# A change to a kernel

A Trainium2 kernel in raw Bass. Each change is traced through the code before it is run; then its result is given, and at the end why.

## The inputs

From the reference program:

~~~python
D_MODEL = 1024
BATCH = 1
SEQ = 256
DEPTH = 2
N_MIXERS = 2
DIFF_HEAD_DIM = 64
DIFF_HEADS = D_MODEL // (2 * DIFF_HEAD_DIM)
MOBA_HEAD_DIM = 64
MOBA_HEADS = D_MODEL // MOBA_HEAD_DIM
MOBA_BLOCK = 256
MOBA_TOPK = 3
Q_BLOCK = 128
MOBA_Q_CHUNK = 16
D_FF = 2816
N_EXPERTS = 8
TOP_K_EXPERTS = 2
D_EXPERT = 3584
NORM_EPS = 1e-6
SUBLN_EPS = 1e-5
N_DIFF_LAYERS = (DEPTH + 1) // 2
N_MOBA_LAYERS = DEPTH // 2
kernel_name = 'hybrid_diffattn_moba_moe_trunk'
_drawn_inputs = setup_inputs
def setup_inputs(seed: int = 0) -> dict:
    key = jax.random.key(seed)
    ks = jax.random.split(key, 18)
    D = D_MODEL
    nrm = jax.random.normal
    return {
        'x': nrm(ks[0], (BATCH, SEQ, D), jnp.float32),
        'norm_mix': 1.0 + 0.02 * nrm(ks[1], (DEPTH, D), jnp.float32),
        'norm_ffn': 1.0 + 0.02 * nrm(ks[2], (DEPTH, D), jnp.float32),
        'diff_w_qkv': nrm(ks[3], (N_DIFF_LAYERS, D, 3 * D), jnp.float32) * D ** -0.5,
        'diff_w_o': nrm(ks[4], (N_DIFF_LAYERS, D, D), jnp.float32) * D ** -0.5,
        'diff_lambda': 0.1 * nrm(ks[5], (N_DIFF_LAYERS, 4, DIFF_HEAD_DIM), jnp.float32),
        'diff_subln': 1.0 + 0.02 * nrm(ks[6], (N_DIFF_LAYERS, 2 * DIFF_HEAD_DIM), jnp.float32),
        'moba_w_qkv': nrm(ks[7], (N_MOBA_LAYERS, D, 3 * D), jnp.float32) * D ** -0.5,
        'moba_w_o': nrm(ks[8], (N_MOBA_LAYERS, D, D), jnp.float32) * D ** -0.5,
        'ffn_w_gate': nrm(ks[9], (N_DIFF_LAYERS, D, D_FF), jnp.float32) * D ** -0.5,
        'ffn_w_up': nrm(ks[10], (N_DIFF_LAYERS, D, D_FF), jnp.float32) * D ** -0.5,
        'ffn_w_down': nrm(ks[11], (N_DIFF_LAYERS, D_FF, D), jnp.float32) * D_FF ** -0.5,
        'moe_router': nrm(ks[12], (N_MOBA_LAYERS, D, N_EXPERTS), jnp.float32) * D ** -0.5,
        'moe_w_gate': nrm(ks[13], (N_MOBA_LAYERS, N_EXPERTS, D, D_EXPERT), jnp.float32) * D ** -0.5,
        'moe_w_up': nrm(ks[14], (N_MOBA_LAYERS, N_EXPERTS, D, D_EXPERT), jnp.float32) * D ** -0.5,
        'moe_w_down': nrm(ks[15], (N_MOBA_LAYERS, N_EXPERTS, D_EXPERT, D), jnp.float32) * D_EXPERT ** -0.5,
        'final_norm': 1.0 + 0.02 * nrm(ks[16], (D,), jnp.float32),
    }
def setup_inputs(seed=0):
    import zlib
    import numpy as np
    out = dict(_drawn_inputs(seed))
    spreads = {}
    factors = {}
    for name, (base, spread) in spreads.items():
        noise = np.random.default_rng([zlib.crc32(name.encode()), seed]).standard_normal(out[name].shape)
        drawn = base * np.exp(spread * noise) if base else spread * noise
        out[name] = __import__('jax').numpy.asarray(drawn.astype(out[name].dtype))
    for name, factor in factors.items():
        out[name] = (out[name] * factor).astype(out[name].dtype)
    return out
~~~

## The kernel

This version passes the check below. Parts that the changes do not touch are left out, as marked.

~~~python
import math
from contextlib import ExitStack
import numpy as np
import concourse.bass as bass
from concourse import mybir
F32 = mybir.dt.float32
F32R = mybir.dt.float32r
I32 = mybir.dt.int32
U32 = mybir.dt.uint32
ALU = mybir.AluOpType
ACT = mybir.ActivationFunctionType
AX = mybir.AxisListType
P = 128
GROUP = 512
RING = 7
HL = 6
AHEAD = 5
GS = 8
# ... lines 19 to 22 left out
def trunk(nc, x, norm_mix, norm_ffn, diff_w_qkv, diff_w_o, diff_lambda, diff_subln, moba_w_qkv, moba_w_o,
          ffn_w_gate, ffn_w_up, ffn_w_down, moe_router, moe_w_gate, moe_w_up, moe_w_down, final_norm, out):
    _, T, D = x.shape
    TB = T // P
    KD = D // P
    FF = ffn_w_gate.shape[2]
    E, DE = moe_w_gate.shape[1], moe_w_gate.shape[3]
    W = 512
# ... lines 31 to 33 left out
    PAIRS = D // P
    UNITS = PAIRS * TB
    EPS, SUB_EPS, SUB = 1e-6, 1e-5, 1.0 - (0.8 - 0.6 * math.exp(0.0))
    LAM_INIT = 0.8 - 0.6 * math.exp(0.0)
# ... lines 38 to 41 left out
    slots = []
    def cols(w, k, c, n):
        return w[0].rearrange("(k p) n -> p k n", p=P)[:, :, c:c + n]
    def rows(w, r, n):
        return w[0][r:r + n, :].rearrange("(g p) n -> p g n", p=P)
# ... lines 47 to 53 stand in the diff
            slots.append((rows(wo, r, W), GS))
        if layer == 0:
# ... lines 56 to 58 left out
            for c in range(NF + 1):
# ... lines 60 to 64 left out
                if c > 0:
                    down_slot[c - 1] = len(slots)
                    slots.append((rows(ffn_w_down, (c - 1) * W, width[c - 1]), width[c - 1] // P * D // GROUP))
# ... lines 68 to 73 stand in the diff
    dve_upto = [n - pool_upto[n] for n in range(NG + 1)]
    item_slots = [("gate", 0), ("up", 0)]
# ... lines 76 to 82 left out
    with ExitStack() as ctx:
        def sb(name, shape, dt=F32, stack=ctx):
            return stack.enter_context(nc.sbuf_tensor(name, shape, dt))
        def sem(name):
            return ctx.enter_context(nc.semaphore(name))
        ring = sb("ring", [P, RING, SLOT])
        whi = sb("whi", [P, HL, GROUP], F32R)
        wlo = sb("wlo", [P, HL, GROUP], F32R)
        xhi = sb("xhi", [P, KD, T], F32R)
        xlo = sb("xlo", [P, KD, T], F32R)
        res = sb("res", [P, TB, D])
        rowbuf = sb("rowbuf", [P, TB, D])
        rt = sb("rt", [P, KD, E])
        expert_no = sb("expert_no", [P, E])
        ident = sb("ident", [P, P])
        ones = sb("ones", [P, P])
        before = sb("before", [P, P])
        slotno = sb("slotno", [P, P])
        gain_rows = sb("gain_rows", [40, P])
        gain_cols = sb("gain_cols", [P, 40])
        small = sb("small", [P, 16])
        ssq = sb("ssq", [P, 5, TB])
        rstd = sb("rstd", [P, 5, TB])
        q_scale = sb("q_scale", [P, 2, PAIRS])
# ... lines 107 to 109 left out
        prob_inv = sb("prob_inv", [P, 2, UNITS, 2])
        mix = sb("mix", [P, UNITS])
        head_ssq = sb("head_ssq", [P, TB, PAIRS])
        head_rstd = sb("head_rstd", [P, TB, PAIRS])
        attn = ExitStack()
        qT = sb("qT", [P, PAIRS, T], F32, attn)
        kT = sb("kT", [P, PAIRS, T], F32, attn)
        val = sb("val", [P, TB, D], F32, attn)
        probs = sb("probs", [P, 2, 2, T], F32, attn)
        lam = probs[:, 0, 0, :].rearrange("p (a d) -> p a d", a=4)
        lam_prod = probs[:, 0, 1, 0:64]
        junk = sb("junk", [P, P], F32, attn)
        probsT = sb("probsT", [P, 2, 4, P], F32, attn)
# ... lines 123 to 125 left out
        gain = hid[:, :, :].rearrange("p b n -> p (b n)")
# ... lines 127 to 156 left out
        extra_f = sb("extra_f", [P, 4])
        extra = sb("extra", [P, 4], I32)
# ... lines 159 to 166 stand in the diff
        hi_done = sem("hi_done")
        lo_dve = sem("lo_dve")
        lo_pool = sem("lo_pool")
        group_used = sem("group_used")
        consts = sem("consts")
        ones_set = sem("ones_set")
        gains_T = sem("gains_T")
        gains_set = sem("gains_set")
        lam_exp = sem("lam_exp")
        lam_dot = sem("lam_dot")
# ... lines 177 to 179 left out
        turn_done = sem("turn_done")
        xhi_done = sem("xhi_done")
        xlo_done = sem("xlo_done")
        qkv_done = sem("qkv_done")
        score_done = sem("score_done")
        min_done = sem("min_done")
        exp_done = sem("exp_done")
        mixed = sem("mixed")
        probT_done = sem("probT_done")
        probT_out = sem("probT_out")
        pv_done = sem("pv_done")
        o_done = sem("o_done")
        o_ssq = sem("o_ssq")
# ... lines 193 to 224 left out
        m_hlo = sem("m_hlo")
# ... lines 226 to 231 stand in the diff
            return ring[:, s % RING, g * GROUP:(g + 1) * GROUP]
        def wait_group(eng, n):
            if by_pool[n]:
                eng.wait_ge(lo_pool, pool_upto[n + 1])
            else:
                eng.wait_ge(lo_dve, dve_upto[n + 1])
# ... lines 238 to 246 left out
        def wait_item_group(eng, i, m):
# ... lines 248 to 250 left out
            else:
# ... lines 252 to 262 stand in the diff
                    sp.wait_ge(lo_pool, pool_upto[n])
                dst = ring[:, s % RING, 0:groups * GROUP].rearrange("p (k n) -> p k n", n=src.shape[2])
                sp.dma_start(dst, src).then_inc(slot_full[s % RING], 16)
# ... lines 266 to 275 left out
            def item(e):
                for j, (kind, c) in enumerate(item_slots):
# ... lines 278 to 280 left out
                    else:
                        w = moe_w_gate if kind == "gate" else moe_w_up
                        src = w[0][e, :, c * W:(c + 1) * W].rearrange("(k p) n -> p k n", p=P)
# ... lines 284 to 293 left out
            for tb in range(TB):
                sp.wait_ge(out_rows, tb + 1)
                sp.dma_start(out[0, tb * P:(tb + 1) * P, :], rowbuf[:, tb, :]).then_inc(stored, 16)
# ... lines 297 to 307 stand in the diff
                    s, g = group_of[m]
                    if g == 0:
                        act.wait_ge(slot_full[s % RING], 16 * (s // RING + 1))
                    if m >= HL:
                        act.wait_ge(group_used, m - HL + 1)
                    nc.scalar.copy(whi[:, m % HL, :], ring_group(s, g)).then_inc(hi_done, 1)
                split[0] = max(split[0], min(n, NG))
            def square_sums(norm, arrived):
                for tb in range(TB):
# ... lines 317 to 336 stand in the diff
                keys = (u % TB + 1) * P
                if u >= 2:
# ... lines 339 to 386 stand in the diff
                square_sums(2 * layer + 1, lambda tb: (res_done, 2 * TB * layer + tb + 1))
                if layer == 0:
                    build(2)
                    for c in range(NF):
                        w = width[c]
                        split_to(first_group[gate_slot[c] + 1] + AHEAD)
                        act.wait_ge(group_used, first_group[gate_slot[c] + 1])
                        nc.scalar.activation(hid[:, :, 0:w], psA[:, :, 0:w], ACT.Silu).then_inc(silu_done, 1)
                        last = down_slot[c - 1] if c else up_slot[c]
# ... lines 396 to 450 left out
        def _(pool):
            links = [0]
            def link(ins):
                links[0] += 1
                ins.then_inc(chain_pool, 1)
                pool.wait_ge(chain_pool, links[0])
# ... lines 457 to 476 left out
            def halve_to(n):
                for m in range(halved[0], min(n, NG)):
                    if by_pool[m]:
                        s, g = group_of[m]
                        pool.wait_ge(hi_done, m + 1)
                        nc.gpsimd.tensor_tensor(wlo[:, m % HL, :], ring_group(s, g), f(whi[:, m % HL, :]),
                                                ALU.subtract).then_inc(lo_pool, 1)
                halved[0] = max(halved[0], min(n, NG))
            def root(norm):
                for tb in range(TB):
                    pool.wait_ge(ssq_done, TB * norm + tb + 1)
                    at = rstd[:, norm, tb:tb + 1]
# ... lines 489 to 496 stand in the diff
                nc.gpsimd.tensor_tensor(at, at, halfneg[:, 0:PAIRS], ALU.pow).then_inc(o_rstd, 1)
            halve_to(first_group[first_slot["ffn", 0]] + HL)
# ... lines 499 to 515 left out
        def _(dve):
            links = [0]
            def link(ins):
                links[0] += 1
                ins.then_inc(chain_dve, 1)
                dve.wait_ge(chain_dve, links[0])
            halved = [0]
            def halve_to(n):
                for m in range(halved[0], min(n, NG)):
                    if not by_pool[m]:
                        s, g = group_of[m]
                        dve.wait_ge(hi_done, m + 1)
# ... lines 528 to 557 stand in the diff
                keys = (u % TB + 1) * P
# ... lines 559 to 565 stand in the diff
                ins.then_inc(min_done, 1)
            def combine(u):
                keys = (u % TB + 1) * P
                dve.wait_ge(exp_done, u + 1)
                link(nc.vector.reciprocal(prob_inv[:, 0, u, :], prob_sum[:, 0, u, :]))
                link(nc.vector.tensor_scalar(mix[:, u:u + 1], prob_sum[:, 0, u, 0:1], prob_inv[:, 0, u, 1:2],
                                             small[:, 4:5], ALU.mult, ALU.mult))
# ... lines 573 to 604 stand in the diff
            for layer in range(2):
                for pair in range(PAIRS):
# ... lines 607 to 654 stand in the diff
                for tb, ps in enumerate((psA, psB)):
# ... lines 656 to 662 stand in the diff
                    halve_to(first_group[up_slot[c] + 1] + AHEAD)
                    dve.wait_ge(silu_done, c + 1)
                    dve.wait_ge(group_used, first_group[up_slot[c] + 1])
                    nc.vector.tensor_tensor(hid[:, :, 0:w], psB[:, :, 0:w], hid[:, :, 0:w], ALU.mult).then_inc(hid_done, 1)
                    last = down_slot[c - 1] if c else up_slot[c]
                    halve_to(first_group[last + 1] + AHEAD)
                    for q in range(w // (2 * P)):
                        dve.wait_ge(hhi_done, 2 * c + q + 1)
                        nc.vector.tensor_tensor(
                            hlo[:, 2 * q:2 * q + 2, :].rearrange("p k t -> p (k t)"), psB[:, q, :],
                            f(hhi[:, 2 * q:2 * q + 2, :]).rearrange("p k t -> p (k t)"), ALU.subtract).then_inc(hlo_done, 1)
                end = first_group[first_slot["qkv", 1]]
                halve_to(end + HL)
# ... lines 676 to 689 stand in the diff
            for tb in range(TB):
# ... lines 691 to 693 left out
            nc.vector.tensor_tensor(wtmp[:, 1, :], top[:, :, 1], top[:, :, 0], ALU.subtract).then_inc(wdiff, 1)
# ... lines 695 to 812 left out
            for tb in range(TB):
                dve.wait_ge(rstd_done, TB * 4 + tb + 1)
                nc.vector.scalar_tensor_tensor(out=rowbuf[:, tb, :], in0=res[:, tb, :], scalar=rstd[:, 4, tb:tb + 1],
                                               in1=gain, op0=ALU.mult, op1=ALU.mult).then_inc(out_rows, 1)
        @block.tensor
        def _(pe):
            mm = nc.tensor.matmul
            def three(ps, xh, xl, wh, wl, start, stop, shared=False):
# ... lines 821 to 829 stand in the diff
                        pe.wait_ge(rows_done, ROWS_BEFORE[b] + q // 2 + 1)
                    for tb in range(TB):
# ... lines 832 to 885 stand in the diff
                n, tb = UNITS * layer + u, u % TB
                if layer == 0:
# ... lines 888 to 948 stand in the diff
                for c in range(NF + 1):
# ... lines 950 to 1072 left out
~~~

## The check

Each version is built for the chip and then run in the instruction-level simulator with its race detector on. The run must end, and the outputs must be finite and agree with the reference within bounds. A version can fail by a data race, a semaphore race, a deadlock, NaN or inf, wrong values, a read of memory that it has not written, or a refusal by the build. The simulator fills memory that was never written with NaN and refuses most reads of bytes that still belong to an earlier tile. The race detector takes semaphore waits and drains, with what follows from them, as order. Queue order serves between TensorE's matmuls and transposes, except in the row-tile case below; on another engine it does not order a compute instruction's write after an earlier compute instruction's read, whatever the distance. It also counts as data races, when nothing orders them, two engines on one PSUM bank and 32-partition quadrant, reads included; two matmuls from different row tiles of one tiling mode into one bank and quadrant; and two Pool instructions in which different Q7 cores both read or both write the same 16 partitions, the cores being counted from each operand's start partition. A wait on an engine's compute instruction covers its earlier compute instructions. Most reads of SBUF or PSUM bytes last written under another tensor's name are refused, padding included.

## Change 1, to the kernel above

~~~diff
--- before.py
+++ after.py
@@ -47,7 +47,7 @@
     first_slot = {}
     for layer, (wqkv, wo) in enumerate(((diff_w_qkv, diff_w_o), (moba_w_qkv, moba_w_o))):
         first_slot["qkv", layer] = len(slots)
-        for c in (0, D, W, D + W, 2 * D, 2 * D + W):
+        for c in (0, D, 2 * D, W, D + W, 2 * D + W):
             slots.append((cols(wqkv, KD, c, W), GS))
         first_slot["wo", layer] = len(slots)
         for r in (0, W):
@@ -68,6 +68,15 @@
     NS = len(slots)
     first_group = [sum(g for _, g in slots[:s]) for s in range(NS + 1)]
     NG = first_group[NS]
+    STEPS = UNITS + 2
+    FILL = ([4, 4, 3, 3, 3, 3, 3, 2, 3, 3, 1, 0, 1, 1, 1, 1, 1, 0], [4, 4, 3, 3, 3, 3, 3, 2, 3, 3, 1, 0, 1, 1, 1, 1, 1, 1])
+    HALF_BUILD = 11
+    filled = [[first_group[first_slot["qkv", layer] + 2] + sum(FILL[layer][:t]) for t in range(STEPS + 1)]
+              for layer in range(2)]
+    ends = [[[s for s in range(first_slot["qkv", layer] + 2, first_slot["wo", layer])
+              if filled[layer][t] < first_group[s + 1] <= filled[layer][t + 1]] for t in range(STEPS)]
+            for layer in range(2)]
+    assert all(filled[layer][11] == first_group[first_slot["wo", layer]] for layer in range(2))
     group_of = [(s, g) for s in range(NS) for g in range(slots[s][1])]
     by_pool = [g % POOL_EVERY == POOL_EVERY - 1 for _, g in group_of]
     pool_upto = [sum(by_pool[:n]) for n in range(NG + 1)]
@@ -159,8 +168,9 @@
         psA = ctx.enter_context(nc.psum_tensor("psA", [P, 2, W], F32))
         psB = ctx.enter_context(nc.psum_tensor("psB", [P, 2, W], F32))
         psY = ctx.enter_context(nc.psum_tensor("psY", [P, 4, W], F32))
-        x_in = sem("x_in")
-        small_in = sem("small_in")
+        x_in = [sem(f"x_in{tb}") for tb in range(TB)]
+        gains_in = sem("gains_in")
+        lam_in = sem("lam_in")
         gain_in = sem("gain_in")
         router_in = sem("router_in")
         slot_full = [sem(f"slot_full{r}") for r in range(RING)]
@@ -226,6 +236,9 @@
         out_rows = sem("out_rows")
         stored = sem("stored")
         block = ctx.enter_context(nc.Block())
+        def repeat(ap, dim, n):
+            layout = [list(d) for d in ap.ap]
+            return bass.AP(ap.tensor, ap.offset, layout[:dim] + [[0, n]] + layout[dim:])
         def f(ap):
             return ap.bitcast(F32)
         def ring_group(s, g):
@@ -252,11 +265,23 @@
                 eng.wait_ge(lo_dve, i * (IG - IG // POOL_EVERY) + (dve_upto[NG] + m - pool_m + 1))
         BUILDS = [("norm", 0), ("attn", 0), ("norm", 1), ("norm", 2), ("attn", 1), ("norm", 3)]
         ROWS_BEFORE = [0, 2, 4, 6, None, 8]
+        GAIN_ROW = (0, 2 * KD, KD, 3 * KD)
         ROWS_GAINED = 11
+        def turned(b, q):
+            if BUILDS[b][0] == "norm":
+                return psY[:, q, :]
+            return psA[:, q, :] if q < 2 else psY[:, q - 2, :]
         @block.sync
         def _(sp):
-            sp.dma_start(res[:, :, :], x[0].rearrange("(b p) d -> p b d", p=P)).then_inc(x_in, 16)
+            for tb in range(TB):
+                sp.dma_start(res[:, tb, :], x[0, tb * P:(tb + 1) * P, :]).then_inc(x_in[tb], 16)
+            sp.dma_start(gain_rows[0:2 * KD, :], norm_mix.rearrange("l (k p) -> (l k) p", p=P)).then_inc(gains_in, 16)
+            sp.dma_start(gain_rows[2 * KD:4 * KD, :], norm_ffn.rearrange("l (k p) -> (l k) p", p=P)).then_inc(gains_in, 16)
+            sp.dma_start(gain_rows[4 * KD:4 * KD + 1, :], diff_subln[:, :]).then_inc(gains_in, 16)
             for s, (src, groups) in enumerate(slots):
+                if s == 2:
+                    sp.dma_start(lam, diff_lambda[0].partition_broadcast(P)).then_inc(lam_in, 16)
+                    sp.dma_start(rt[:, :, :], moe_router[0].rearrange("(k p) e -> p k e", p=P)).then_inc(router_in, 16)
                 if s >= RING:
                     n = first_group[s - RING + 1]
                     sp.wait_ge(lo_dve, dve_upto[n])
@@ -297,11 +322,6 @@
             sp.wait_ge(stored, 16 * TB)
         @block.scalar
         def _(act):
-            for row, src in ((0, norm_mix[0]), (KD, norm_ffn[0]), (2 * KD, norm_mix[1]), (3 * KD, norm_ffn[1])):
-                act.dma_start(gain_rows[row:row + KD, :], src.rearrange("(k p) -> k p", p=P)).then_inc(small_in, 16)
-            act.dma_start(gain_rows[4 * KD:4 * KD + 1, :], diff_subln[:, :]).then_inc(small_in, 16)
-            act.dma_start(lam, diff_lambda[0].partition_broadcast(P)).then_inc(small_in, 16)
-            act.dma_start(rt[:, :, :], moe_router[0].rearrange("(k p) e -> p k e", p=P)).then_inc(router_in, 16)
             split = [0]
             def split_to(n):
                 for m in range(split[0], min(n, NG)):
@@ -317,20 +337,21 @@
                     act.wait_ge(*arrived(tb))
                     nc.scalar.activation(rowbuf[:, tb, :], res[:, tb, :], ACT.Square,
                                          accum_out=ssq[:, norm, tb:tb + 1]).then_inc(ssq_done, 1)
-            def build(b):
+            def build(b, first=0, last=KD // 2):
                 kind, j = BUILDS[b]
-                for q in range(KD // 2):
+                for q in range(first, last):
+                    bank = turned(b, q)
                     act.wait_ge(turn_done, 4 * b + q + 1)
                     if kind == "norm":
                         for k in range(2 * q, 2 * q + 2):
-                            col = (0, KD, 2 * KD, 3 * KD)[j] + k
-                            ins = nc.scalar.activation(xhi[:, k, :], psY[:, q, (k % 2) * T:(k % 2 + 1) * T], ACT.Copy,
+                            col = GAIN_ROW[j] + k
+                            ins = nc.scalar.activation(xhi[:, k, :], bank[:, (k % 2) * T:(k % 2 + 1) * T], ACT.Copy,
                                                        scale=gain_cols[:, col:col + 1])
                     elif j == 0:
-                        ins = nc.scalar.activation(xhi[:, 2 * q:2 * q + 2, :], psY[:, q, :], ACT.Copy,
+                        ins = nc.scalar.activation(xhi[:, 2 * q:2 * q + 2, :], bank, ACT.Copy,
                                                    scale=gain_cols[:, 4 * KD:4 * KD + 1])
                     else:
-                        ins = nc.scalar.copy(xhi[:, 2 * q:2 * q + 2, :], psY[:, q, :])
+                        ins = nc.scalar.copy(xhi[:, 2 * q:2 * q + 2, :], bank)
                     ins.then_inc(xhi_done, 1)
             def exps(layer, u):
                 n = UNITS * layer + u
@@ -339,48 +360,58 @@
                     act.wait_ge(probT_done, n - 1)
                 act.wait_ge(min_done, n + 1)
                 for i in range(2):
-                    ins = nc.scalar.activation(probs[:, u % 2, i, 0:keys], psY[:, 2 * (u % 2) + i, 0:keys], ACT.Exp,
+                    ins = nc.scalar.activation(probs[:, u % 2, i, 0:keys], psY[:, u % 2, i * T:i * T + keys], ACT.Exp,
                                                scale=-1.0, bias=score_min[:, layer, u, i:i + 1],
                                                accum_out=prob_sum[:, layer, u, i:i + 1])
                 ins.then_inc(exp_done, 1)
-            def copy_probT(u):
-                blocks = u % TB + 1
-                act.wait_ge(probT_done, u + 1)
+            def copy_probT(layer, u):
+                n = UNITS * layer + u
+                blocks = (u % TB + 1) * (1 if layer == 0 else 2)
+                act.wait_ge(probT_done, n + 1)
                 if u >= 2:
-                    act.wait_ge(pv_done, u - 1)
-                nc.scalar.copy(probsT[:, u % 2, 0:blocks, :], psA[:, u % 2, 0:blocks * P]).then_inc(probT_out, 1)
+                    act.wait_ge(pv_done, n - 1)
+                nc.scalar.copy(probsT[:, u % 2, 0:blocks, :], psY[:, 2, 0:blocks * P]).then_inc(probT_out, 1)
+            def copy_out(layer, j):
+                half, kind = divmod(j, 3)
+                act.wait_ge(group_used, first_group[first_slot["qkv", layer] + j + 1])
+                ps = psA if j % 2 == 0 else psB
+                if kind == 0:
+                    for b in range(4):
+                        pair = 4 * half + b
+                        ins = nc.scalar.activation(qT[:, pair, :], ps[:, b // 2, (b % 2) * T:(b % 2 + 1) * T],
+                                                   ACT.Copy, scale=q_scale[:, layer, pair:pair + 1])
+                elif kind == 1:
+                    ins = nc.scalar.copy(kT[:, 4 * half:4 * half + 4, :], ps[:, :, :])
+                else:
+                    ins = nc.scalar.copy(val[:, :, half * W:(half + 1) * W], ps[:, :, :])
+                ins.then_inc(qkv_done, 1)
+            square_sums(0, lambda tb: (x_in[tb], 16))
             split_to(HL)
-            square_sums(0, lambda tb: (x_in, 16))
-            act.wait_ge(lam_dot, 1)
-            nc.scalar.activation(small[:, 2:4], small[:, 0:2], ACT.Exp).then_inc(lam_exp, 1)
             act.wait_ge(gains_set, 1)
             for layer in range(2):
                 if layer == 1:
                     square_sums(2, lambda tb: (res_done, TB + tb + 1))
                 build(3 * layer)
                 s0 = first_slot["qkv", layer]
-                for j in range(6):
+                for j in range(2):
                     split_to(first_group[s0 + j + 1] + AHEAD)
-                    act.wait_ge(group_used, first_group[s0 + j + 1])
-                    ps = psA if j % 2 == 0 else psB
-                    if j in (0, 2):
-                        for b in range(4):
-                            pair = 2 * j + b
-                            ins = nc.scalar.activation(qT[:, pair, :], ps[:, b // 2, (b % 2) * T:(b % 2 + 1) * T],
-                                                       ACT.Copy, scale=q_scale[:, layer, pair:pair + 1])
-                    elif j in (1, 3):
-                        ins = nc.scalar.copy(kT[:, 2 * j - 2:2 * j + 2, :], ps[:, :, :])
-                    else:
-                        ins = nc.scalar.copy(val[:, :, (j - 4) * W:(j - 3) * W], ps[:, :, :])
-                    ins.then_inc(qkv_done, 1)
-                split_to(first_group[first_slot["wo", layer]] + HL)
-                for u in range(UNITS):
-                    exps(layer, u)
-                    if layer == 0 and u >= 1:
-                        copy_probT(u - 1)
+                    copy_out(layer, j)
                 if layer == 0:
-                    copy_probT(UNITS - 1)
-                build(3 * layer + 1)
+                    act.wait_ge(lam_dot, 1)
+                    nc.scalar.activation(small[:, 2:4], small[:, 0:2], ACT.Exp).then_inc(lam_exp, 1)
+                for t in range(STEPS):
+                    if t < UNITS:
+                        exps(layer, t)
+                    split_to(filled[layer][t] + AHEAD + FILL[layer][t] // 2)
+                    if 1 <= t <= UNITS:
+                        copy_probT(layer, t - 1)
+                    split_to(filled[layer][t + 1] + AHEAD)
+                    for s in ends[layer][t]:
+                        copy_out(layer, s - s0)
+                    if t == HALF_BUILD:
+                        build(3 * layer + 1, 0, 2)
+                split_to(first_group[first_slot["wo", layer] + 1] + AHEAD)
+                build(3 * layer + 1, 2, 4)
                 if layer == 1:
                     act.dma_start(gain, norm_ffn[1].partition_broadcast(P)).then_inc(gain_in, 16)
                 split_to(first_group[first_slot["wo", layer] + 2] + HL)
@@ -489,8 +520,11 @@
                     link(nc.gpsimd.tensor_scalar(at, ssq[:, norm, tb:tb + 1], 1.0 / D, EPS, ALU.mult, ALU.add))
                     nc.gpsimd.tensor_tensor(at, at, halfneg[:, 0:1], ALU.pow).then_inc(rstd_done, 1)
             root(0)
-            halve_to(first_group[first_slot["wo", 0]] + HL)
             for half in range(2):
+                if half == 0:
+                    halve_to(filled[0][UNITS // 2 + 2] + AHEAD)
+                else:
+                    halve_to(first_group[first_slot["wo", 0] + 1] + AHEAD)
                 pool.wait_ge(o_ssq, (half + 1) * UNITS // 2)
                 at = head_rstd[:, half, :]
                 link(nc.gpsimd.tensor_scalar(at, head_ssq[:, half, :], 1.0 / P, SUB_EPS, ALU.mult, ALU.add))
@@ -528,30 +562,31 @@
                         nc.vector.tensor_tensor(wlo[:, m % HL, :], ring_group(s, g), f(whi[:, m % HL, :]),
                                                 ALU.subtract).then_inc(lo_dve, 1)
                 halved[0] = max(halved[0], min(n, NG))
-            def norm_rows(norm):
+            def norm_diag(norm):
                 for tb in range(TB):
                     dve.wait_ge(rstd_done, TB * norm + tb + 1)
-                    nc.vector.tensor_scalar(rowbuf[:, tb, :], res[:, tb, :], rstd[:, norm, tb:tb + 1], None,
+                    nc.vector.tensor_scalar(rowbuf[:, tb, 0:P], ident[:, :], rstd[:, norm, tb:tb + 1], None,
                                             ALU.mult).then_inc(rows_done, 1)
-            def build(b):
+            def build(b, first=0, last=KD // 2):
                 kind, j = BUILDS[b]
-                for q in range(KD // 2):
+                for q in range(first, last):
+                    bank = turned(b, q)
                     dve.wait_ge(xhi_done, 4 * b + q + 1)
                     if kind == "norm":
                         for k in range(2 * q, 2 * q + 2):
-                            col = (0, KD, 2 * KD, 3 * KD)[j] + k
+                            col = GAIN_ROW[j] + k
                             ins = nc.vector.scalar_tensor_tensor(
-                                out=xlo[:, k, :], in0=psY[:, q, (k % 2) * T:(k % 2 + 1) * T],
+                                out=xlo[:, k, :], in0=bank[:, (k % 2) * T:(k % 2 + 1) * T],
                                 scalar=gain_cols[:, col:col + 1], in1=f(xhi[:, k, :]), op0=ALU.mult, op1=ALU.subtract)
                     else:
                         hi = f(xhi[:, 2 * q:2 * q + 2, :]).rearrange("p k t -> p (k t)")
                         lo = xlo[:, 2 * q:2 * q + 2, :].rearrange("p k t -> p (k t)")
                         if j == 0:
                             ins = nc.vector.scalar_tensor_tensor(
-                                out=lo, in0=psY[:, q, :], scalar=gain_cols[:, 4 * KD:4 * KD + 1], in1=hi,
+                                out=lo, in0=bank, scalar=gain_cols[:, 4 * KD:4 * KD + 1], in1=hi,
                                 op0=ALU.mult, op1=ALU.subtract)
                         else:
-                            ins = nc.vector.tensor_tensor(lo, psY[:, q, :], hi, ALU.subtract)
+                            ins = nc.vector.tensor_tensor(lo, bank, hi, ALU.subtract)
                     ins.then_inc(xlo_done, 1)
             def minima(layer, u):
                 n = UNITS * layer + u
@@ -559,7 +594,7 @@
                 d = dist[:, 0:P] if u % TB == 0 else dist[:, P:3 * P]
                 dve.wait_ge(score_done, n + 1)
                 for i in range(2):
-                    s = psY[:, 2 * (u % 2) + i, 0:keys]
+                    s = psY[:, u % 2, i * T:i * T + keys]
                     ins = nc.vector.tensor_tensor_reduce(
                         out=s, in0=s, in1=d, scale=slopes[layer][2 * (u // TB) + i], scalar=3e38, op0=ALU.add,
                         op1=ALU.min, accum_out=score_min[:, layer, u, i:i + 1])
@@ -573,32 +608,26 @@
                 nc.vector.scalar_tensor_tensor(
                     out=probs[:, u % 2, 0, 0:keys], in0=probs[:, u % 2, 1, 0:keys], scalar=mix[:, u:u + 1],
                     in1=probs[:, u % 2, 0, 0:keys], op0=ALU.mult, op1=ALU.add).then_inc(mixed, 1)
-            def invert_and_copy(u):
-                blocks = 2 * (u % TB + 1)
+            def invert(u):
                 dve.wait_ge(exp_done, UNITS + u + 1)
                 nc.vector.reciprocal(prob_inv[:, 1, u, :], prob_sum[:, 1, u, :]).then_inc(mixed, 1)
-                dve.wait_ge(probT_done, UNITS + u + 1)
-                if u >= 2:
-                    dve.wait_ge(pv_done, UNITS + u - 1)
-                nc.vector.tensor_copy(probsT[:, u % 2, 0:blocks, :],
-                                      psA[:, u % 2, 0:blocks * P]).then_inc(probT_out, 1)
             def output_rows(layer, u):
                 pair, tb = u // TB, u % TB
                 dve.wait_ge(pv_done, UNITS * layer + u + 1)
                 rows_ = rowbuf[:, tb, pair * P:(pair + 1) * P]
                 if layer == 0:
-                    nc.vector.tensor_scalar(rows_, psB[:, u % 2, 0:P], prob_inv[:, 0, u, 0:1], None,
+                    nc.vector.tensor_scalar(rows_, psY[:, 3, 0:P], prob_inv[:, 0, u, 0:1], None,
                                             ALU.mult).then_inc(o_done, 1)
                     dve.wait_ge(o_done, u + 1)
+                    at = tb * (PAIRS // 2) + pair % (PAIRS // 2)
                     nc.vector.tensor_tensor_reduce(
                         out=junk[:, :], in0=rows_, in1=rows_, scale=1.0, scalar=0.0, op0=ALU.mult, op1=ALU.add,
-                        accum_out=head_ssq[:, u // (UNITS // 2), u % (UNITS // 2):u % (UNITS // 2) + 1]).then_inc(o_ssq, 1)
+                        accum_out=head_ssq[:, pair // (PAIRS // 2), at:at + 1]).then_inc(o_ssq, 1)
                 else:
                     dve.wait_ge(mixed, UNITS + u + 1)
-                    for i in range(2):
-                        ins = nc.vector.tensor_scalar(rows_[:, 64 * i:64 * i + 64], psB[:, u % 2, 64 * i:64 * i + 64],
-                                                      prob_inv[:, 1, u, i:i + 1], None, ALU.mult)
-                    ins.then_inc(o_done, 1)
+                    nc.vector.tensor_tensor(rows_.rearrange("p (i d) -> p i d", i=2),
+                                            psY[:, 3, 0:P].rearrange("p (i d) -> p i d", i=2),
+                                            repeat(prob_inv[:, 1, u, :], 2, 64), ALU.mult).then_inc(o_done, 1)
             def add_to_residual(tb, ps):
                 r = res[:, tb, :]
                 return nc.vector.tensor_tensor(r, ps.rearrange("p b n -> p (b n)"), r, ALU.add)
@@ -607,48 +636,54 @@
                     for i in range(2):
                         nc.vector.memset(q_scale[64 * i:64 * i + 64, layer, pair:pair + 1],
                                          -SCALE / slopes[layer][2 * pair + i])
-            dve.wait_ge(small_in, 16 * 6)
-            for i in range(2):
-                ins = nc.vector.tensor_tensor_reduce(
-                    out=lam_prod, in0=lam[:, 2 * i, :], in1=lam[:, 2 * i + 1, :], scale=1.0, scalar=0.0,
-                    op0=ALU.mult, op1=ALU.add, accum_out=small[:, i:i + 1])
-                if i == 0:
-                    link(ins)
-            ins.then_inc(lam_dot, 1)
             halve_to(HL)
+            dve.wait_ge(consts, 1)
+            norm_diag(0)
             dve.wait_ge(gains_T, 1)
             nc.vector.tensor_copy(gain_cols[:, 0:4 * KD], psA[:, 0, 0:4 * KD])
             nc.vector.tensor_scalar(gain_cols[:, 4 * KD:4 * KD + 1], psA[:, 0, 4 * KD:4 * KD + 1], SUB, None,
                                     ALU.mult).then_inc(gains_set, 1)
-            norm_rows(0)
-            dve.wait_ge(lam_exp, 1)
-            link(nc.vector.tensor_tensor(small[:, 5:6], small[:, 3:4], small[:, 2:3], ALU.subtract))
-            link(nc.vector.tensor_scalar(small[:, 4:5], small[:, 5:6], -LAM_INIT, None, ALU.add))
             for layer in range(2):
                 build(3 * layer)
-                halve_to(first_group[first_slot["wo", layer]] + HL)
+                halve_to(filled[layer][0] + AHEAD)
                 if layer == 0:
-                    dve.wait_ge(consts, 1)
-                for u in range(UNITS + 2):
-                    if u < UNITS:
-                        minima(layer, u)
-                    if 1 <= u <= UNITS:
+                    dve.wait_ge(lam_in, 16)
+                    for i in range(2):
+                        ins = nc.vector.tensor_tensor_reduce(
+                            out=lam_prod, in0=lam[:, 2 * i, :], in1=lam[:, 2 * i + 1, :], scale=1.0, scalar=0.0,
+                            op0=ALU.mult, op1=ALU.add, accum_out=small[:, i:i + 1])
+                        if i == 0:
+                            link(ins)
+                    ins.then_inc(lam_dot, 1)
+                    dve.wait_ge(lam_exp, 1)
+                    link(nc.vector.tensor_tensor(small[:, 5:6], small[:, 3:4], small[:, 2:3], ALU.subtract))
+                    link(nc.vector.tensor_scalar(small[:, 4:5], small[:, 5:6], -LAM_INIT, None, ALU.add))
+                for t in range(STEPS):
+                    if t < UNITS:
+                        minima(layer, t)
+                    if 1 <= t <= UNITS:
                         if layer == 0:
-                            combine(u - 1)
+                            combine(t - 1)
                         else:
-                            invert_and_copy(u - 1)
-                    if u >= 2:
-                        output_rows(layer, u - 2)
-                    if layer == 0 and u in (UNITS // 2 + 1, UNITS + 1):
-                        half = 0 if u < UNITS else 1
+                            invert(t - 1)
+                    halve_to(filled[layer][t] + AHEAD + FILL[layer][t] // 2)
+                    if t >= 2:
+                        output_rows(layer, t - 2)
+                    halve_to(filled[layer][t + 1] + AHEAD)
+                    if layer == 0 and t in (UNITS // 2 + 2, STEPS - 1):
+                        half = 0 if t < UNITS else 1
+                        if half:
+                            halve_to(first_group[first_slot["wo", 0] + 1] + AHEAD)
                         dve.wait_ge(o_rstd, half + 1)
-                        for m in range(half * UNITS // 2, (half + 1) * UNITS // 2):
-                            pair, tb = m // TB, m % TB
-                            rows_ = rowbuf[:, tb, pair * P:(pair + 1) * P]
-                            ins = nc.vector.tensor_scalar(
-                                rows_, rows_, head_rstd[:, half, m % (UNITS // 2):m % (UNITS // 2) + 1], None, ALU.mult)
+                        for tb in range(TB):
+                            rows_ = rowbuf[:, tb, half * W:(half + 1) * W].rearrange("p (h d) -> p h d", d=P)
+                            factor = head_rstd[:, half, tb * (PAIRS // 2):(tb + 1) * (PAIRS // 2)]
+                            ins = nc.vector.tensor_tensor(rows_, rows_, repeat(factor, 2, P), ALU.mult)
                         ins.then_inc(rows_done, 1)
-                build(3 * layer + 1)
+                    if t == HALF_BUILD:
+                        build(3 * layer + 1, 0, 2)
+                halve_to(first_group[first_slot["wo", layer] + 1] + AHEAD)
+                build(3 * layer + 1, 2, 4)
                 end = first_group[first_slot["wo", layer] + 2]
                 halve_to(end + HL)
                 dve.wait_ge(group_used, end)
@@ -656,7 +691,7 @@
                     add_to_residual(tb, ps[:, :, :]).then_inc(res_done, 1)
                 if layer == 1:
                     break
-                norm_rows(1)
+                norm_diag(1)
                 build(2)
                 for c in range(NF):
                     w = width[c]
@@ -676,14 +711,16 @@
                 dve.wait_ge(group_used, end)
                 for tb in range(TB):
                     add_to_residual(tb, psY[:, 2 * tb:2 * tb + 2, :]).then_inc(res_done, 1)
-                norm_rows(2)
+                norm_diag(2)
             dve.wait_ge(rt_split, 1)
             nc.vector.tensor_tensor(rt_lo[:, :, :], rt[:, :, :], f(rt_hi[:, :, :]), ALU.subtract).then_inc(rt_split, 1)
-            norm_rows(3)
+            norm_diag(3)
             build(5)
             dve.wait_ge(gain_in, 16)
+            dve.wait_ge(turn_done, 4 * 6)
             for tb in range(TB):
-                ins = nc.vector.tensor_tensor(rowbuf[:, tb, :], rowbuf[:, tb, :], gain, ALU.mult)
+                ins = nc.vector.scalar_tensor_tensor(out=rowbuf[:, tb, :], in0=res[:, tb, :], scalar=rstd[:, 3, tb:tb + 1],
+                                                     in1=gain, op0=ALU.mult, op1=ALU.mult)
             ins.then_inc(rows_done, 1)
             dve.wait_ge(logit_mm, 1)
             link(nc.vector.tensor_copy(logit[:, :, :], psA[:, 0, 0:TB * E].rearrange("p (b e) -> p b e", e=E)))
@@ -821,9 +858,9 @@
                 mm(ps, xh, wh, start=start, stop=False, skip_group_check=shared)
                 mm(ps, xh, wl, start=False, stop=False, skip_group_check=shared)
                 return mm(ps, xl, wh, start=False, stop=stop, skip_group_check=shared)
-            def build(b):
+            def build(b, first=0, last=KD // 2):
                 kind, j = BUILDS[b]
-                for q in range(KD // 2):
+                for q in range(first, last):
                     if b == 4:
                         pe.wait_ge(o_done, UNITS + (q // 2 + 1) * UNITS // 2)
                     elif kind == "attn":
@@ -832,54 +869,82 @@
                         if kind == "norm" and q == 0:
                             pe.wait_ge(rows_done, ROWS_BEFORE[b] + tb + 1)
                         for k in range(2):
-                            ins = nc.tensor.transpose(psY[:, q, k * T + tb * P:k * T + (tb + 1) * P],
-                                                      rowbuf[:, tb, (2 * q + k) * P:(2 * q + k + 1) * P], ident[:, :])
+                            at = turned(b, q)[:, k * T + tb * P:k * T + (tb + 1) * P]
+                            chunk = slice((2 * q + k) * P, (2 * q + k + 1) * P)
+                            if kind == "norm":
+                                ins = mm(at, res[:, tb, chunk], rowbuf[:, tb, 0:P], start=True, stop=True)
+                            else:
+                                ins = nc.tensor.transpose(at, rowbuf[:, tb, chunk], ident[:, :])
                     ins.then_inc(turn_done, 1)
+            def cols_group(s, g, b, ps, w=W):
+                n, per = first_group[s] + g, GROUP // w
+                wait_group(pe, n)
+                for kk in range(per):
+                    k = per * g + kk
+                    pe.wait_ge(xlo_done, 4 * b + k // 2 + 1)
+                    for tb in range(TB):
+                        xs = slice(tb * P, (tb + 1) * P)
+                        ws = slice(kk * w, (kk + 1) * w)
+                        ins = three(ps[:, tb, 0:w], xhi[:, k, xs], xlo[:, k, xs], whi[:, n % HL, ws],
+                                    wlo[:, n % HL, ws], k == 0, k == KD - 1)
+                ins.then_inc(group_used, 1)
             def cols_slot(s, b, ps, w=W):
-                per = GROUP // w
                 for g in range(slots[s][1]):
-                    n = first_group[s] + g
-                    wait_group(pe, n)
-                    for kk in range(per):
-                        k = per * g + kk
-                        if k % 2 == 0:
-                            pe.wait_ge(xlo_done, 4 * b + k // 2 + 1)
-                        for tb in range(TB):
-                            xs = slice(tb * P, (tb + 1) * P)
-                            ws = slice(kk * w, (kk + 1) * w)
-                            ins = three(ps[:, tb, 0:w], xhi[:, k, xs], xlo[:, k, xs], whi[:, n % HL, ws],
-                                        wlo[:, n % HL, ws], k == 0, k == KD - 1)
-                    ins.then_inc(group_used, 1)
-            def turned_slot(s, b, ps):
-                for k in range(KD):
-                    n = first_group[s] + k
-                    wait_group(pe, n)
-                    pe.wait_ge(xlo_done, 4 * b + k // 2 + 1)
-                    for fb in range(4):
-                        ws = slice(fb * P, (fb + 1) * P)
-                        ins = three(ps[:, fb // 2, (fb % 2) * T:(fb % 2 + 1) * T], whi[:, n % HL, ws],
-                                    wlo[:, n % HL, ws], xhi[:, k, :], xlo[:, k, :],
-                                    k == 0 and fb % 2 == 0, k == KD - 1, shared=True)
-                    ins.then_inc(group_used, 1)
+                    cols_group(s, g, b, ps, w)
+            def turned_group(s, k, b, ps):
+                n = first_group[s] + k
+                wait_group(pe, n)
+                pe.wait_ge(xlo_done, 4 * b + k // 2 + 1)
+                for fb in range(4):
+                    ws = slice(fb * P, (fb + 1) * P)
+                    ins = three(ps[:, fb // 2, (fb % 2) * T:(fb % 2 + 1) * T], whi[:, n % HL, ws],
+                                wlo[:, n % HL, ws], xhi[:, k, :], xlo[:, k, :],
+                                k == 0 and fb % 2 == 0, k == KD - 1, shared=True)
+                ins.then_inc(group_used, 1)
+            def qkv_group(layer, j, g):
+                if g == 0:
+                    if j >= 2:
+                        pe.wait_ge(qkv_done, 6 * layer + j - 1)
+                    elif layer == 0:
+                        pe.wait_ge(gains_set, 1)
+                (cols_group if j % 3 == 2 else turned_group)(first_slot["qkv", layer] + j, g, 3 * layer,
+                                                             psA if j % 2 == 0 else psB)
+            def rows_group(s, g, left, outs, first, last):
+                n, (k, half) = first_group[s] + g, divmod(g, 2)
+                wait_group(pe, n)
+                xh, xl = left(k)
+                for tb in range(TB):
+                    xs = slice(tb * P, (tb + 1) * P)
+                    ins = three(outs[tb][:, half, :], xh[:, xs], xl[:, xs], whi[:, n % HL, :],
+                                wlo[:, n % HL, :], first and k == 0, last and g >= slots[s][1] - 2)
+                ins.then_inc(group_used, 1)
             def rows_slot(s, left, outs, first, last):
                 for g in range(slots[s][1]):
-                    n, (k, half) = first_group[s] + g, divmod(g, 2)
-                    wait_group(pe, n)
-                    xh, xl = left(k)
-                    for tb in range(TB):
-                        xs = slice(tb * P, (tb + 1) * P)
-                        ins = three(outs[tb][:, half, :], xh[:, xs], xl[:, xs], whi[:, n % HL, :],
-                                    wlo[:, n % HL, :], first and k == 0, last and g >= slots[s][1] - 2)
-                    ins.then_inc(group_used, 1)
+                    rows_group(s, g, left, outs, first, last)
+            def wo_group(layer, j, g):
+                def attn_left(k):
+                    if j == 0 and g == 0:
+                        pe.wait_ge(xlo_done, 4 * (3 * layer + 1) + 2)
+                    elif j == 1:
+                        pe.wait_ge(xlo_done, 4 * (3 * layer + 1) + 2 + k // 2 + 1)
+                    return xhi[:, 4 * j + k, :], xlo[:, 4 * j + k, :]
+                rows_group(first_slot["wo", layer] + j, g, attn_left, (psA, psB), j == 0, j == 1)
+            def fill(layer, first, last):
+                for n in range(first, last):
+                    s, g = group_of[n]
+                    if s < first_slot["wo", layer]:
+                        qkv_group(layer, s - first_slot["qkv", layer], g)
+                    else:
+                        wo_group(layer, s - first_slot["wo", layer], g)
             def scores(layer, u):
                 n, pair, tb = UNITS * layer + u, u // TB, u % TB
                 keys = (tb + 1) * P
-                pe.wait_ge(qkv_done, 6 * layer + (2 if pair < 4 else 4))
+                pe.wait_ge(qkv_done, 6 * layer + (2 if pair < PAIRS // 2 else 5))
                 if u >= 2:
                     pe.wait_ge(exp_done, n - 1)
                 for i in range(2):
                     rows_ = slice(64 * i, 64 * i + 64)
-                    ins = mm(psY[:, 2 * (u % 2) + i, 0:keys], qT[rows_, pair, tb * P:(tb + 1) * P],
+                    ins = mm(psY[:, u % 2, i * T:i * T + keys], qT[rows_, pair, tb * P:(tb + 1) * P],
                              kT[rows_, pair, 0:keys], start=True, stop=True)
                 ins.then_inc(score_done, 1)
             def turn_probs(layer, u):
@@ -888,61 +953,55 @@
                     pe.wait_ge(mixed, u + 1)
                 else:
                     pe.wait_ge(exp_done, n + 1)
-                if u >= 2:
-                    pe.wait_ge(probT_out, n - 1)
-                else:
-                    pe.wait_ge(qkv_done, 6 * layer + 5)
+                if u >= 1:
+                    pe.wait_ge(probT_out, n)
                 at = 0
                 for i in range(1 if layer == 0 else 2):
                     for kb in range(tb + 1):
-                        ins = nc.tensor.transpose(psA[:, u % 2, at * P:(at + 1) * P],
+                        ins = nc.tensor.transpose(psY[:, 2, at * P:(at + 1) * P],
                                                   probs[:, u % 2, i, kb * P:(kb + 1) * P], ident[:, :])
                         at += 1
                 ins.then_inc(probT_done, 1)
             def weigh_values(layer, u):
                 n, pair, tb = UNITS * layer + u, u // TB, u % TB
                 pe.wait_ge(probT_out, n + 1)
-                if u >= 2:
-                    pe.wait_ge(o_done, n - 1)
-                else:
-                    pe.wait_ge(qkv_done, 6 * layer + 6)
+                pe.wait_ge(qkv_done, 6 * layer + (3 if pair < PAIRS // 2 else 6))
+                if u >= 1:
+                    pe.wait_ge(o_done, n)
                 heads = 1 if layer == 0 else 2
                 wide = P // heads
                 for i in range(heads):
                     for kb in range(tb + 1):
                         c = pair * P + i * wide
-                        ins = mm(psB[:, u % 2, i * wide:(i + 1) * wide], probsT[:, u % 2, i * (tb + 1) + kb, :],
+                        ins = mm(psY[:, 3, i * wide:(i + 1) * wide], probsT[:, u % 2, i * (tb + 1) + kb, :],
                                  val[:, kb, c:c + wide], start=kb == 0, stop=kb == tb)
                 ins.then_inc(pv_done, 1)
             pe.wait_ge(consts, 1)
-            pe.wait_ge(small_in, 16 * 6)
+            pe.wait_ge(gains_in, 16 * 3)
             nc.tensor.transpose(psA[:, 0, 0:4 * KD + 1], gain_rows[0:4 * KD + 1, :],
                                 ident[0:4 * KD + 1, 0:4 * KD + 1]).then_inc(gains_T, 1)
             for layer in range(2):
                 b = 3 * layer
                 build(b)
-                s0 = first_slot["qkv", layer]
-                for j in range(6):
-                    if j >= 2:
-                        pe.wait_ge(qkv_done, 6 * layer + j - 1)
-                    elif layer == 0:
-                        pe.wait_ge(gains_set, 1)
-                    (turned_slot if j < 4 else cols_slot)(s0 + j, b, psA if j % 2 == 0 else psB)
-                for u in range(UNITS + 2):
-                    if u < UNITS:
-                        scores(layer, u)
-                    if 1 <= u <= UNITS:
-                        turn_probs(layer, u - 1)
-                    if u >= 2:
-                        weigh_values(layer, u - 2)
-                build(b + 1)
-                pe.wait_ge(o_done, UNITS * (layer + 1))
                 for j in range(2):
-                    def attn_left(g, j=j):
-                        k = 4 * j + g
-                        pe.wait_ge(xlo_done, 4 * (b + 1) + k // 2 + 1)
-                        return xhi[:, k, :], xlo[:, k, :]
-                    rows_slot(first_slot["wo", layer] + j, attn_left, (psA, psB), j == 0, j == 1)
+                    for g in range(GS):
+                        qkv_group(layer, j, g)
+                for t in range(STEPS):
+                    start, stop = filled[layer][t], filled[layer][t + 1]
+                    middle = start + FILL[layer][t] // 2
+                    if t < UNITS:
+                        scores(layer, t)
+                    fill(layer, start, middle)
+                    if 1 <= t <= UNITS:
+                        turn_probs(layer, t - 1)
+                    fill(layer, middle, stop)
+                    if t >= 2:
+                        weigh_values(layer, t - 2)
+                    if t == HALF_BUILD:
+                        build(b + 1, 0, 2)
+                fill(layer, filled[layer][STEPS], first_group[first_slot["wo", layer] + 1])
+                build(b + 1, 2, 4)
+                fill(layer, first_group[first_slot["wo", layer] + 1], first_group[first_slot["wo", layer] + 2])
                 if layer == 1:
                     break
                 build(2)
~~~

### Trace

1. Hunks in order.
- qkv slot order becomes Q0, K0, V0, Q1, K1, V1.
- `STEPS`, `FILL`, `filled`, `ends`: a schedule of weight groups per attention step.
- `x_in` becomes one semaphore per block; `gains_in` and `lam_in` replace `small_in`.
- `repeat` builds a zero-step AP; `turned` picks the bank of a transpose.
- SP takes over the small DMAs; ACT loses them.
- ACT: `build` by range; `exps` reads `psY[:, u % 2, i * T:...]`; `copy_probT` reads psY bank 2; `copy_out` is interleaved.
- Pool: `halve_to` limits.
- DVE: `norm_diag`, `minima` addresses, `invert`, `output_rows` from psY bank 3, half scaling, the final `rowbuf`.
- PE: matmul by a diagonal, group functions, `scores`, `turn_probs`, `weigh_values`, fill loop.

2. Schedule. D=1024, T=256, so KD=8, TB=2, PAIRS=8, UNITS=16, STEPS=18. The first eleven FILL entries sum to 4+4+3+3+3+3+3+2+3+3+1 = 32, four slots of 8, so the assert holds. Cumulative sums are 4, 8, 11, 14, 17, 20, 23, 25, 28, 31, 32. Slot ends 8, 16, 24, 32 fall in t = 1, 4, 7, 10 for j = 2, 3, 4, 5. The layer sums are 37 and 38, so five or six wo groups precede the tail of wo slot 0.

3. Loads and gains. Do the rows match? `norm_mix` fills rows 0..15 layer by layer and `norm_ffn` fills 16..31; GAIN_ROW = (0, 16, 8, 24) maps mix0, ffn0, mix1, ffn1. Row 32 is subln. Three DMAs share `gains_in`, and the wait is for the full 48, so no partial count satisfies it. The DMA of `lam` fills `probs[:, 0, 0, :]`; DVE waits `lam_in` 16, and the first `exps` on ACT follows its own `lam_dot` wait. Both reads of lam precede that write.

4. `norm_diag`. It writes `rowbuf[:, tb, 0:P]` = ident scaled by rstd after `rstd_done`, which follows `ssq_done`, hence ACT's Square write to rowbuf. `consts` is waited on before ident is read. PE computes res_chunk.T @ diag, the scaled transpose. Counts: norm0 gives rows_done 1, 2; halves 3, 4; norm1 5, 6; norm2 7, 8; norm3 9, 10; the gain rows 11. These agree with `ROWS_BEFORE` and `ROWS_GAINED`. The gain rows' rewrite of rowbuf waits `turn_done` 24, which covers PE's reads of the diagonal.

5. `copy_out` and psA/psB. j=2 on psA waits `qkv_done` 1, j=3 on psB waits 2, j=5 waits 4. Scores for pairs 0..3 wait 2 (Q0, K0), later pairs wait 5 (through K1). `weigh_values` waits 3 or 6 for V. These agree with the new order.

6. Do the half builds into psA overlap a reader? `build(b + 1, 0, 2)` comes at the end of t=11. At t=10 PE ran `weigh_values(8)`, which waits `qkv_done` 6*layer+6, so both psA and psB were read out. wo_group(j=0, g=0) waits `xlo_done` for two quarters, which covers the psA reads by DVE and, through `xhi_done`, by ACT.

7. Deadlock at t=10, layer 0? DVE halves to filled[11]+5, then waits `o_rstd` 1. ACT needs `group_used` filled[11]-1 for that split. PE needs Pool's groups below filled[11] = filled[10]+1, and Pool halved to filled[10]+5 before its `o_ssq` wait. That wait, for 8, is met by DVE's `output_rows(7)` at t=9. At t=17 both Pool and DVE halve to the end of wo slot 0 plus 5 first, with PE free to consume those groups. No cycle appears.

8. head_ssq indexing: `at = tb * 4 + pair % 4` in half `pair // 4`; the scaling uses `head_rstd[:, half, tb * 4:(tb + 1) * 4]` repeated over P. The indices agree. In0 and out are [P, 4, 128], in1 is [P, 4, 0-step 128]: legal reads for DVE.

9. psY single banks. Bank 2: `turn_probs` u≥1 waits `probT_out` n. Bank 3: `weigh_values` u≥1 waits `o_done` n. At u=0 the earlier readers are build's ACT and DVE, closed by the `xlo_done` waits in `turned_group`. The two heads of `weigh_values` share bank 3, but `probsT` and `val` span all 128 partitions, so only one row tile is involved.

10. `scores`. The old line wrote `psY[:, 2 * (u % 2) + i, 0:keys]`: a bank for each head. The new one is `mm(psY[:, u % 2, i * T:i * T + keys], qT[rows_, pair, ...], kT[rows_, pair, 0:keys], ...)` with `rows_ = slice(64 * i, 64 * i + 64)`. For u=0, keys=128: i=0 contracts partitions 0..63 and writes columns 0..127 of bank 0; i=1 contracts partitions 64..127 and writes columns 256..383 of the same bank 0. For u=1, keys=256, both halves of bank 1 are written. For u=15, bank 1 again.

11. Does queue order close this? The contraction rows start at 0 and 64, so the pair are different row tiles of one 64-row tiling, and both outputs cover all 128 PSUM partitions, hence all four quadrants. The Trainium skill's TensorE page says such matmuls on distinct row groups run concurrently, and its PSUM page says different row tiles may not access one bank at once, raising a collision or losing sums; software must synchronise them. Disjoint columns do not help, since a bank is a single RAM per partition. Between the two `mm` calls no wait stands: `score_done` is incremented only on the second, and the `exp_done` wait comes before both. The check grants queue order except across row tiles. This pair is therefore an unordered PSUM conflict.

12. Elsewhere in scores: bank u%2 is reused after `exp_done` n-1, and that ACT read follows DVE's in-place minima, so unit-to-unit reuse is ordered. The fault lies only between the two heads of one unit, but it occurs in all 32 units, from t=0 of layer 0.

13. Weighing: the schedule, counts, row gains and single-bank reuse trace cleanly. The shared bank for two row tiles in `scores` is present on every schedule, at the first attention step, before anything could reach an output. The forecast is a data race on psY bank 0 between the two score matmuls of unit 0.

Verdict before the run: it fails with a data race (chance of passing: 4 in 100).

### Result

The version failed with a data race.

~~~text
PsumBankConflict: PSUM bank conflict (core 0): PE WRITE(psY) and the earlier PE WRITE(psY) both use PSUM bank 4, partitions 0-31, and nothing orders them: the earlier instruction is PE instruction #210 and engine PE is only synchronized with PE instructions through #209. PSUM collision: two Tensor Engine matmuls from different row tiles (stationary operands at SBUF partitions 0 and 64, tiling mode 64x128) write the same PSUM bank quadrant (partitions 0-127 and 0-127) without ordering. The PE array runs different row tiles of one tiling mode concurrently; on trn2 this is NRT error 1004 (PSUM_COLLISION) at 4 or more fp32 columns per matmul and silently wrong sums at 1-2 columns.
Prior Instruction I-4609 :  PE Matmult wait:S[qkv_done]>=2 out=[dt.float32@psY_set:[[2048, 128], [1, 128]]] in=[dt.float32@kT_set:[[2048, 64], [1, 128]], dt.float32@qT_set:[[2048, 64], [1, 128]]] start_tensor_calc=True stop_tensor_calc=True tile_size=(64, 128) tile_position=(0, 0) 
Current Instruction I-4610 :  PE Matmult out=[dt.float32@psY_set+256:[[2048, 128], [1, 128]]] in=[dt.float32@kT_set+131072:[[2048, 64], [1, 128]], dt.float32@qT_set+131072:[[2048, 64], [1, 128]]] start_tensor_calc=True stop_tensor_calc=True tile_size=(64, 128) tile_position=(64, 0)  update:S[score_done]++1
~~~

## Trying a fix

Step 11 found it: instruction #210 is unit 0's second score matmul, at SBUF partition 64, and PE is synchronized only through #209, its first, at partition 0. Both write bank 4, psY bank 0. An increment and a wait between them must supply the order.

~~~diff
--- before.py
+++ after.py
@@ -193,4 +193,5 @@
         qkv_done = sem("qkv_done")
         score_done = sem("score_done")
+        head_scored = sem("head_scored")
         min_done = sem("min_done")
         exp_done = sem("exp_done")
@@ -947,4 +948,7 @@
                     ins = mm(psY[:, u % 2, i * T:i * T + keys], qT[rows_, pair, tb * P:(tb + 1) * P],
                              kT[rows_, pair, 0:keys], start=True, stop=True)
+                    if i == 0:
+                        ins.then_inc(head_scored, 1)
+                        pe.wait_ge(head_scored, n + 1)
                 ins.then_inc(score_done, 1)
             def turn_probs(layer, u):
~~~

The first matmul of each unit increments `head_scored`, and PE waits for `n + 1` before the second, so the row tiles no longer overlap and psY keeps one bank per unit. Over both layers n runs from 0 to 31, one increment each, and the wait needs only an instruction already issued, so no deadlock arises. The remaining risk is a second fault behind the first, in the left-out lines or the interleaved schedule. Chance of passing: 85 in 100.

The patched version passed the check.

The pass confirms that the missing order between the two heads' score matmuls was the fault, and that none the check can see remains; the patched version was not run on a chip. The try misread the instruction numbers: the message calls #210 the earlier instruction, so #210 is unit 0's first score matmul, at partition 0, and #209 is the PE instruction before it. The patch cures it, since the second matmul now waits for the first to complete. It gives up the overlap of the two row tiles within a unit, but keeps one bank per unit.

## Why change 1 failed

The deciding rule is in the check's text and the Trainium skill's PSUM page: matmuls from different row tiles of one tiling mode may not write one bank and 32-partition quadrant at once, and software must order them. Before the change, `2 * (u % 2) + i` gave each head its own bank.

A chip would meet the fault too: with 128 or 256 columns the skill page gives measured error 1004. This kernel was not run on a chip.

The trace in hindsight. The trace's forecast was right, and for the reported cause. Steps 10 and 11 decided it, and both hold: step 10 compared the old and new bank indices and found the row starts, and step 11 found no wait between the two `mm` calls.

The pass of the patched version settles, for the simulator, the doubts closed in steps 3 to 9: the fill schedule's possible deadlock, the psA half build, single banks 2 and 3, and the repeated operands.

To carry over. When a change packs matmul outputs that had separate PSUM banks into one, check the start partitions of the contraction operands. If they select different row tiles of one tiling mode and the outputs share a 32-partition quadrant, disjoint columns and queue order do not order the writes, so look for a semaphore wait or a drain between them.
